# A change to a kernel

A Trainium2 kernel in Tile for eight cores. Each change is traced through the code before it is run; then its result is given, and at the end why.

## The inputs

From the reference program:

~~~python
D_MODEL = 1024
BATCH = 1
SEQ = 512
DEPTH = 1
DEC_BATCH = 1
DEC_SEQ = 1024
PAST_LEN = 128
HEAD_DIM = 64
H_A = 8
N_GROUPS_B = 3
HG_B = 4
H_B = N_GROUPS_B * HG_B
WINDOWS_B = (128, 512, 2048)
DILATIONS_B = (1, 4, 16)
BLK = 64
GRID_W = 64
WIN_ROWS = 8
WIN_COLS = 16
NUM_BUCKETS = 32
T5_MAX_DIST = 1024
D_FF = 4 * D_MODEL
EPS = 1e-6
NEG = -1e30
QA_W = H_A * HEAD_DIM
QB_W = H_B * HEAD_DIM
IN_W = 3 * QA_W + 3 * QB_W + 2 * D_MODEL
kernel_name = "hybrid_natten_dilated_encoder"
_drawn_inputs = setup_float32
def setup_float32(seed: int = 0) -> dict:
    key = jax.random.key(0)
    ks = jax.random.split(key, 16)
    f32 = jnp.float32
    def nrm(k, shape, scale):
        return jax.random.normal(k, shape, f32) * scale
    return {
        "x_prompt": nrm(ks[0], (BATCH, SEQ, D_MODEL), 1.0),
        "x_sample": nrm(ks[1], (DEC_BATCH, DEC_SEQ, D_MODEL), 1.0),
        "norm_mix": 1.0 + nrm(ks[2], (DEPTH, D_MODEL), 0.02),
        "w_in": nrm(ks[3], (DEPTH, D_MODEL, IN_W), D_MODEL ** -0.5),
        "q_norm_a": 1.0 + nrm(ks[4], (DEPTH, HEAD_DIM), 0.02),
        "k_norm_a": 1.0 + nrm(ks[5], (DEPTH, HEAD_DIM), 0.02),
        "q_norm_b": 1.0 + nrm(ks[6], (DEPTH, HEAD_DIM), 0.02),
        "k_norm_b": 1.0 + nrm(ks[7], (DEPTH, HEAD_DIM), 0.02),
        "rpb_a": nrm(ks[8], (DEPTH, H_A, 2 * WIN_ROWS - 1, 2 * WIN_COLS - 1), 0.1),
        "t5_bias": nrm(ks[9], (NUM_BUCKETS, H_B), 0.1),
        "w_branch_a": nrm(ks[10], (DEPTH, QA_W, D_MODEL), QA_W ** -0.5),
        "w_branch_b": nrm(ks[11], (DEPTH, HG_B * HEAD_DIM, D_MODEL), (HG_B * HEAD_DIM) ** -0.5),
        "w_out": nrm(ks[12], (DEPTH, D_MODEL, D_MODEL), D_MODEL ** -0.5),
        "norm_mlp": 1.0 + nrm(ks[13], (DEPTH, D_MODEL), 0.02),
        "w_up": nrm(ks[14], (DEPTH, D_MODEL, D_FF), D_MODEL ** -0.5),
        "w_down": nrm(ks[15], (DEPTH, D_FF, D_MODEL), D_FF ** -0.5),
    }
def setup_float32(seed=0):
    import zlib
    import numpy as np
    out = dict(_drawn_inputs(seed))
    spreads = {}
    factors = {'norm_mix': 8.0,
     'q_norm_a': 8.0,
     'k_norm_a': 8.0,
     'q_norm_b': 8.0,
     'k_norm_b': 8.0,
     'rpb_a': 6.992,
     't5_bias': 8.0,
     'norm_mlp': 8.609}
    for name, (base, spread) in spreads.items():
        noise = np.random.default_rng([zlib.crc32(name.encode()), seed]).standard_normal(out[name].shape)
        drawn = base * np.exp(spread * noise) if base else spread * noise
        out[name] = __import__('jax').numpy.asarray(drawn.astype(out[name].dtype))
    for name, factor in factors.items():
        out[name] = (out[name] * factor).astype(out[name].dtype)
    return out
def setup_inputs():
    return {k: jnp.asarray(v).astype(jnp.bfloat16) for k, v in setup_float32(0).items()}
~~~

## The kernel

This version passes the check below.

~~~python
from contextlib import ExitStack
import ml_dtypes
import numpy as np
import concourse.tile as tile
from concourse import bass, mybir
ACT = mybir.ActivationFunctionType
ALU = mybir.AluOpType
AX = mybir.AxisListType
F32 = mybir.dt.float32
BF = mybir.dt.bfloat16
F16 = mybir.dt.float16
EPS = 1e-6
NEG = -1e30
GROUPS = [list(range(8))]
NB = 6
SEQ_OF = [0, 0, 1, 1, 1, 1]
SEQ_BLOCKS = [[0, 1], [2, 3, 4, 5]]
Q1, Q2, K1, K2, Q0, QA, K0, KA, VA, V0, V1, V2 = [64 * i for i in range(12)]
SLOT_Q0, SLOT_QA = 4, 5
def input_shard_spec():
    return {"rpb_a": (None, ("core_a", "core_b", "hbm"), None, None)}
def _buckets(rel):
    half = 16
    ret = np.where(rel > 0, half, 0)
    n = np.abs(rel)
    max_exact = half // 2
    large = max_exact + (
        np.log(np.maximum(n, 1) / max_exact) / np.log(1024 / max_exact) * (half - max_exact)
    ).astype(np.int32)
    large = np.minimum(large, half - 1)
    return (ret + np.where(n < max_exact, n, large)).astype(np.int32)
def _t5_select(par):
    idx = np.arange(320)
    rel_own = 2 * (idx - 159)
    rel_oth = rel_own + 1 - 2 * par
    rel1 = 2 * (np.arange(512) - 255)
    rel2 = 2 * (np.arange(1024) - 511)
    cols = []
    for rel, dil in ((rel_own, 1), (rel_oth, 1), (rel1, 4), (rel2, 16)):
        valid = (rel % dil == 0) & (np.abs(rel) <= 64 * dil)
        m = np.zeros((33, len(rel)), np.float32)
        b = _buckets(rel)
        for j in range(len(rel)):
            m[b[j] if valid[j] else 32, j] = 1.0
        cols.append(m)
    return np.concatenate(cols, axis=1)
def _rpb_select(par):
    m = np.zeros((31, 192), np.float32)
    for role, k in enumerate((0, 1 - 2 * par, 2 * par - 1)):
        for i in range(64):
            dc = 2 * (i - 32) + k
            if abs(dc) <= 15:
                m[dc + 15, role * 64 + i] = 1.0
    return m
def _col_mask(par):
    m = np.zeros((128, 2, 2, 32), np.float32)
    a = np.arange(32)
    for qt in range(2):
        c = 2 * a + (par if qt == 0 else 1 - par)
        cs = np.clip(c - 8, 0, 48)
        for kt in range(2):
            kc = 2 * a + (par if kt == 0 else 1 - par)
            ok = (kc[None, :] >= cs[:, None]) & (kc[None, :] < cs[:, None] + 16)
            m[:, qt, kt, :] = np.tile(np.where(ok, 0.0, -NEG), (4, 1))
    return m
def _row_mask():
    m = np.zeros((128, 12), np.float32)
    for r in range(4):
        for rr in range(12):
            d = rr - 4 - r
            m[32 * r : 32 * r + 32, rr] = 0.0 if -4 <= d <= 3 else -NEG
    return m
def _flip_blocks():
    m = np.zeros((128, 128), np.float32)
    for r in range(4):
        for i in range(32):
            m[32 * r + 31 - i, 32 * r + i] = 1.0
    return m
def _bf(a):
    return np.ascontiguousarray(a).astype(ml_dtypes.bfloat16)
def kernel(tc, ins, outs):
    nc = tc.nc
    es = ExitStack()
    with es:
        _body(tc, nc, ins, outs, es)
def _body(tc, nc, ins, outs, es):
    xin = [ins["x_prompt"][0], ins["x_sample"][0]]
    w_in = ins["w_in"][0]
    eye = np.eye(128, dtype=np.float32)
    cst_c = nc.inline_tensor(_bf(np.stack([eye, -eye[::-1], -_flip_blocks()], axis=1)), name="c_mats")
    sel = np.zeros((2, 33, 2368), np.float32)
    for par in range(2):
        sel[par, :, 0:2176] = _t5_select(par)
        sel[par, 0:31, 2176:] = _rpb_select(par)
    sel_c = nc.inline_tensor(_bf(sel), name="c_sel")
    msk = np.stack(
        [np.concatenate([_col_mask(p).reshape(128, 128), _row_mask()], axis=1) for p in range(2)]
    ).astype(np.float32)
    msk_c = nc.inline_tensor(msk, name="c_msk")
    def ids(eng):
        pid = eng.snap(eng.partition_id())
        par = eng.snap(pid % 2)
        return pid, par
    pid_s, par_s = ids(nc.sync)
    oth_s = nc.sync.snap(1 - par_s)
    slot_s = nc.sync.snap(pid_s // 2)
    pid_a = nc.scalar.snap(nc.scalar.partition_id())
    slot_a = nc.scalar.snap(pid_a // 2)
    par_a = nc.scalar.snap(pid_a % 2)
    pid_g, par_g = ids(nc.gpsimd)
    slot_g = nc.gpsimd.snap(pid_g // 2)
    oth_g = nc.gpsimd.snap(1 - par_g)
    nc.scalar.preload_act_table_set("natural_log_exp_and_others")
    es.enter_context(nc.allow_non_contiguous_dma(reason="small strided parameter loads"))
    P = es.enter_context(tc.sbuf_pool(name="persist", bufs=1))
    W3 = es.enter_context(tc.sbuf_pool(name="small", bufs=3))
    M = es.enter_context(tc.sbuf_pool(name="main", bufs=1))
    PS = es.enter_context(tc.psum_pool(name="psum", bufs=1))
    class Ring:
        def __init__(self, *banks):
            self.banks, self.n = banks, 0
        def tile(self, shape, dtype, name):
            bank = self.banks[self.n % len(self.banks)]
            self.n += 1
            return PS.tile(shape, dtype, name=f"{name}{bank}", offset=2048 * bank)
    ps_mm, ps_s, ps_t, ps_v = Ring(0, 1, 2), Ring(3, 4), Ring(5, 6), Ring(7)
    SIZE = {F32: 4, BF: 2, F16: 2}
    class Region:
        def __init__(self, at, end):
            self.at, self.end = at, end
        def tile(self, shape, dtype, name):
            n = int(np.prod(shape[1:])) * SIZE[dtype]
            n = (n + 31) // 32 * 32
            t = M.tile(shape, dtype, name=name, offset=self.at)
            self.at += n
            assert self.at <= self.end, (name, self.at, self.end)
            return t
    K = 1024
    WAT = 164 * K
    mats = P.tile([128, 3, 128], BF, name="mats")
    identb, flip, flipb = mats[:, 0, :], mats[:, 1, :], mats[:, 2, :]
    identh = P.tile([128, 128], F16, name="identh")
    onesb = P.tile([128, 128], BF, name="onesb")
    nc.vector.memset(onesb[:], 1.0)
    gm_bf = P.tile([128, 2, 8], BF, name="gm_bf")
    gm = P.tile([128, 2, 8], F32, name="gm")
    gmix, gmlp = gm[:, 0, :], gm[:, 1, :]
    gq_bf = P.tile([128, 4], BF, name="gq_bf")
    gqk = P.tile([128, 2], F32, name="gqk")
    xT = P.tile([128, 8, 192], BF, name="xT")
    sig = P.tile([128, 16, 192], F16, name="sig")
    RA = P.tile([128, 4, 192], BF, name="RA")
    RB = P.tile([128, 4, 96], BF, name="RB")
    SAB = P.tile([128, 8, 192], BF, name="SAB")
    SA = SAB[0:64, :, :]
    SB = P.tile([128, 8, 96], BF, name="SB")
    R = Region(0, 36 * K)
    xg_ = {g0: R.tile([128, 2, 2, 1024], BF, f"xr{g0}") for g0 in (0, 2, 4)}
    Wq = R.tile([128, 8, 768], BF, "Wq")
    R = Region(36 * K, 60 * K)
    hT = [R.tile([128, 8, 512], F16, f"hT{i}") for i in range(3)]
    R = Region(WAT, WAT + 24 * K)
    t5sel = R.tile([33, 2368], BF, "t5sel")
    fsb = R.tile([1, 2176], BF, "fsb")
    msk_t = R.tile([128, 140], F32, "msk_t")
    rsb = R.tile([15, 192], BF, "rsb")
    rpbT = R.tile([31, 15], BF, "rpbT")
    t5s = R.tile([33, 3], BF, "t5s")
    nc.vector.memset(t5s[:], NEG)
    TT = R.tile([128, 1728], BF, "TT")
    FT = R.tile([128, 3, 12, 32], BF, "FT")
    zp = R.tile([96, 256], F32, "zp")
    zs = R.tile([96, 192], F32, "zs")
    R = Region(60 * K, 92 * K)
    wgate = [R.tile([128, 8, 512], BF, f"wgate{c}") for c in range(4)]
    R = Region(92 * K, WAT)
    QA_ = R.tile([128, 1536], F16, "QAz")
    QB = R.tile([128, 3, 768], F16, "QBz")
    KT = R.tile([128, 2, 1536], F16, "KT")
    VT = R.tile([128, 12, 256], F16, "VT")
    TAF = R.tile([128, 2, 3, 2, 4, 32], BF, "TAF")
    TAI = R.tile([128, 2, 3, 2, 4, 32], BF, "TAI")
    TB = R.tile([128, 1728], BF, "TB")
    S_t = [R.tile([128, 1280], F32, f"S{i}") for i in range(2)]
    P_t = [R.tile([128, 1344], F16, f"Pt{i}") for i in range(3)]
    PT_t = [R.tile([128, 8, 128], F16, f"PT{i}") for i in range(3)]
    sq_t = [R.tile([128, 512], F32, f"sq{i}") for i in range(3)]
    qn_t = [R.tile([128, 512], F16, f"qn{i}") for i in range(2)]
    PH_t = {r0: [R.tile([128, 2, 128], F16, f"PH{r0}_{i}") for i in range(1)] for r0 in (0, 96)}
    o_t = [R.tile([128, 128], F16, f"o{i}") for i in range(3)]
    for t in qn_t:
        nc.vector.memset(t[:], 0.0)
    nc.vector.memset(QA_[0:64, :], 0.0)
    nc.vector.memset(QB[64:128, 0:2, :], 0.0)
    nc.vector.memset(QB[0:64, 2, :], 0.0)
    xo_ = R.tile([96, 2, 1024], BF, "xo")
    xo = [xo_[:, e, :] for e in range(2)]
    xs = R.tile([96, 1024], F16, "xs")
    hTo = R.tile([128, 8, 192], F16, "hTo")
    R = Region(WAT, WAT + 24 * K)
    wa = R.tile([128, 4, 1024], BF, "wa")
    wb = R.tile([128, 2, 4, 1024], BF, "wb")
    rot = {}
    def nxt(lst):
        i = rot.get(id(lst), 0)
        rot[id(lst)] = i + 1
        return lst[i % len(lst)]
    wv = w_in.rearrange("(k p) c -> p k c", p=128)
    def load_x(g0, eng, par, oth):
        s = SEQ_OF[g0]
        b = g0 - SEQ_BLOCKS[s][0]
        view = xin[s].rearrange("(b i two) d -> two i b d", two=2, i=128)
        for o in range(2):
            eng.dma_start(
                out=xg_[g0][:, o, :, :],
                in_=view[bass.ds(par if o == 0 else oth, 1), :, b : b + 2, :].rearrange("o i b d -> (o i) b d"),
            )
    def wload(eng, off, base, idx):
        eng.dma_start(out=Wq[:, :, off : off + 64], in_=wv[:, :, bass.ds(idx * 64 + base, 64)])
    nc.sync.dma_start(out=mats[:], in_=cst_c[:, :, :])
    load_x(0, nc.sync, par_s, oth_s)
    for s, (lo, n) in enumerate(((0, 32), (32, 64))):
        view = xin[s].rearrange("(j p two) d -> j p (two d)", two=2, p=n)
        nc.scalar.dma_start(
            out=xo_[lo : lo + n, :, :].rearrange("p e d -> p (e d)"),
            in_=view[bass.ds(pid_a, 1), :, :].rearrange("j p d -> (j p) d"),
        )
    nc.scalar.dma_start(out=gm_bf[:, 0, :], in_=ins["norm_mix"][0].rearrange("(k p) -> p k", p=128))
    nc.scalar.dma_start(
        out=t5s[0:32, :],
        in_=ins["t5_bias"].rearrange("b (g s) -> s b g", g=3)[bass.ds(slot_a, 1), :, :].rearrange("o b g -> (o b) g"),
    )
    nc.scalar.dma_start(out=t5sel[:], in_=sel_c[bass.ds(par_a, 1), :, :].rearrange("o a b -> (o a) b"))
    for off, base in ((Q0, 1536), (K0, 2304), (V0, 3072), (Q1, 1536 + 256), (Q2, 1536 + 512), (K1, 2304 + 256),
                      (K2, 2304 + 512), (V1, 3072 + 256), (V2, 3072 + 512)):
        wload(nc.sync, off, base, slot_s)
    load_x(2, nc.sync, par_s, oth_s)
    colm = msk_t[:, 0:128].rearrange("p (a b) -> p a b", b=32)
    rowm = msk_t[:, 128:140]
    nc.vector.tensor_copy(gm[:, 0, :], gm_bf[:, 0, :])
    nc.vector.tensor_copy(identh[:], identb)
    msx = P.tile([128, 12], F32, name="msx")
    epsx = P.tile([128, 12], F32, name="epsx")
    rx = P.tile([128, 12], F32, name="rx")
    eps_t = P.tile([128, 1], F32, name="eps_t")
    nc.vector.memset(eps_t[:], EPS)
    def after(inst, prior, reason):
        tc.add_manual_dep(
            inst.ins, prior.ins.name,
            mybir.DependencyInfo(mybir.DependencyClass.Sync, mybir.DependencyReason.DATA),
            reason=reason,
        )
    def warm(n):
        pt = ps_v.tile([128, 512], F32, name="warm_ps")
        for _ in range(n):
            nc.tensor.matmul(
                pt[:], lhsT=onesb[:], rhs=onesb[:].unsqueeze(1).to_broadcast([128, 4, 128]), start=True, stop=True
            )
    def do_group(g0, prior=None):
        i0 = g0 // 2
        for kk in range(4):
            pt = ps_s.tile([128, 2, 512], BF, name="s_ps")
            for k2 in range(2):
                k = 2 * kk + k2
                for j in range(4):
                    tr = nc.tensor.transpose(
                        pt[:, k2, j * 128 : j * 128 + 128],
                        xg_[g0][:, j % 2, j // 2, k * 128 : k * 128 + 128],
                        identb,
                    )
                    if prior is not None and kk == 0:
                        after(tr, prior, "x arrives later")
            nc.scalar.activation(hT[i0][:, 2 * kk, :], pt[:, 0, :], ACT.Copy, scale=gmix[:, 2 * kk : 2 * kk + 1])
            nc.vector.tensor_scalar(
                hT[i0][:, 2 * kk + 1, :], pt[:, 1, :], gmix[:, 2 * kk + 1 : 2 * kk + 2], None, ALU.mult
            )
    def do_qkv(g, o, prior=None):
        t = 2 * g + o
        pos = t * 128
        h = hT[g // 2]
        hp = (t % 4) * 128
        ph = ps_mm.tile([128, 512], F32, name="mm_ps")
        if o == 0:
            pv = ps_mm.tile([128, 512], F32, name="mm_ps")
            for k in range(8):
                lhs = h[:, k, hp : hp + 128]
                mm = nc.tensor.matmul(ph[:], lhsT=lhs, rhs=Wq[:, k, 0:512], start=(k == 0), stop=(k == 7))
                if k == 0 and prior is not None:
                    after(mm, prior, "statistics first")
                mm = nc.tensor.matmul(pv[:, 0:256], lhsT=lhs, rhs=Wq[:, k, 512:768], start=(k == 0), stop=(k == 7))
            h0, nh, vsrc = 0, 8, pv[:, 0:256]
            heads = ph[:]
        else:
            for k in range(8):
                mm = nc.tensor.matmul(
                    ph[:, 0:320], lhsT=h[:, k, hp : hp + 128], rhs=Wq[:, k, 320:640], start=(k == 0), stop=(k == 7)
                )
                if k == 0 and prior is not None:
                    after(mm, prior, "weights arrive later")
            h0, nh, vsrc = 5, 3, ph[:, 192:320]
            heads = ph[:, 0:192]
        n = nh * 64
        sq = nxt(sq_t)
        nc.scalar.activation(sq[:, 0:n], heads, ACT.Square)
        ss = W3.tile([128, 8], F32, name="ss")
        nc.vector.tensor_reduce(
            ss[:, 0:nh], sq[:, 0:n].rearrange("p (h c) -> p h c", c=64), axis=AX.X, op=ALU.add
        )
        lq = W3.tile([128, 8], F32, name="lq")
        rq = W3.tile([128, 8], F32, name="rq")
        nc.scalar.activation(lq[:, 0:nh], ss[:, 0:nh], ACT.Ln, scale=1.0 / 64.0, bias=epsx[:, t : t + 1])
        nc.scalar.activation(rq[:, 0:nh], lq[:, 0:nh], ACT.Exp, scale=-0.5)
        nv = 256 if o == 0 else 128
        nc.scalar.activation(VT[:, t, 0:nv], vsrc, ACT.Copy, scale=rx[:, t : t + 1])
        qn = nxt(qn_t)
        nc.vector.tensor_tensor(
            qn[:, h0 * 64 : h0 * 64 + n].rearrange("p (h c) -> p h c", c=64),
            heads.rearrange("p (h c) -> p h c", c=64),
            rq[:, 0:nh].unsqueeze(2).to_broadcast([128, nh, 64]),
            op=ALU.mult,
        )
        pt = ps_t.tile([128, 4, 128], F16, name="t_ps")
        if o == 0:
            for i in range(4):
                nc.tensor.transpose(pt[:, i, :], qn[:, i * 128 : i * 128 + 128], identh[:])
            own_at = g * 128
            nc.scalar.activation(
                QB[0:64, 0:2, own_at : own_at + 128], pt[0:64, 0::2, :], ACT.Copy, scale=gqk[0:64, 0:1]
            )
            nc.vector.tensor_scalar(
                QB[64:128, 2, own_at : own_at + 128], pt[64:128, 0, :], gqk[64:128, 0:1], None, ALU.mult
            )
            nc.vector.tensor_scalar(QA_[64:128, pos : pos + 128], pt[64:128, 2, :], gqk[64:128, 1:2], None, ALU.mult)
            nc.scalar.copy(KT[:, :, pos : pos + 128], pt[:, 1::2, :])
        else:
            nc.tensor.transpose(pt[:, 0, :], qn[:, Q0 : Q0 + 128], identh[:])
            nc.tensor.transpose(pt[:, 1, :], qn[:, K0 : K0 + 128], identh[:])
            nc.vector.tensor_scalar(QA_[64:128, pos : pos + 128], pt[64:128, 0, :], gqk[64:128, 1:2], None, ALU.mult)
            nc.scalar.copy(KT[:, 1, pos : pos + 128], pt[:, 1, :])
        return mm
    msa = P.tile([96, 8, 2], F32, name="msa")
    for z, at, quads in ((zp, 128, (0,)), (zs, 32, (32, 64))):
        nc.gpsimd.memset(z[:], 0.0)
        for r in quads:
            nc.gpsimd.tensor_copy(z[r : r + 32, at + r : at + r + 32], identb[r : r + 32, r : r + 32])
    def own():
        mso = P.tile([96, 2], F32, name="mso")
        ro = P.tile([96, 2], F32, name="ro")
        for e in range(2):
            nc.scalar.activation(xs[:], xo[e], ACT.Square, scale=1.0 / 32.0, accum_out=mso[:, e : e + 1])
        with tc.manual_schedule(engines={mybir.EngineType.Pool}):
            for off, base in ((QA, 0), (KA, 512), (VA, 1024)):
                wload(nc.gpsimd, off, base, pid_g)
            for col, name in enumerate(("q_norm_b", "k_norm_b")):
                for lo in (0, 64):
                    nc.gpsimd.dma_start(
                        out=gq_bf[lo : lo + 64, col : col + 1], in_=ins[name][0].rearrange("(p o) -> p o", o=1)
                    )
            for col, name in enumerate(("q_norm_a", "k_norm_a")):
                nc.gpsimd.dma_start(
                    out=gq_bf[64:128, 2 + col : 3 + col], in_=ins[name][0].rearrange("(p o) -> p o", o=1)
                )
            with tc.collective(replica_groups=GROUPS, shared_outs=[msa[:]], sems=1) as cc:
                inc = cc.remote_dma_broadcast_einops(
                    msa[:], mso[:], remote_sem=cc.sems[0], repeat="R p e -> S p R e"
                )
                cc.wait_inc(cc.sems[0], inc, acquire=[msa[:]])
            load_x(4, nc.gpsimd, par_g, oth_g)
            nc.gpsimd.dma_start(out=msk_t[:], in_=msk_c[bass.ds(par_g, 1), :, :].rearrange("o a b -> (o a) b"))
            for t in PH_t[0] + PH_t[96] + P_t + o_t:
                nc.gpsimd.memset(t[:], 0.0)
            for c in (2, 3, 0, 1):
                nc.gpsimd.dma_start(out=wgate[c][:], in_=wv[:, :, 3840 + c * 512 : 3840 + c * 512 + 512])
        nc.sync.dma_start(out=rpbT[:], in_=ins["rpb_a"][0, 0].rearrange("r c -> c r"))
        lgo = P.tile([96, 2], F32, name="lgo")
        nc.scalar.activation(lgo[:], mso[:], ACT.Ln, bias=eps_t[0:96, :])
        nc.scalar.activation(ro[:], lgo[:], ACT.Exp, scale=-0.5)
        for e in range(2):
            pt = ps_t.tile([128, 8, 128], BF, name="t_ps")
            for k in range(8):
                nc.tensor.transpose(pt[:, k, 0:96], xo[e][:, k * 128 : k * 128 + 128], identb[0:96, 0:96])
            nc.vector.tensor_copy(xT[:, :, e * 96 : e * 96 + 96], pt[:, :, 0:96])
            nc.vector.tensor_scalar(xs[:], xo[e], ro[:, e : e + 1], None, ALU.mult)
            pt = ps_t.tile([128, 8, 128], F16, name="t_ps")
            for k in range(8):
                nc.tensor.transpose(pt[:, k, 0:96], xs[:, k * 128 : k * 128 + 128], identh[0:96, 0:96])
            nc.vector.tensor_tensor(
                hTo[:, :, e * 96 : e * 96 + 96],
                pt[:, :, 0:96],
                gmix.unsqueeze(2).to_broadcast([128, 8, 96]),
                op=ALU.mult,
            )
    def small_loads():
        nc.sync.dma_start(out=gm_bf[:, 1, :], in_=ins["norm_mlp"][0].rearrange("(k p) -> p k", p=128))
        nc.vector.scalar_tensor_tensor(
            gqk[:, 0:1], gq_bf[:, 0:1], -0.125, gq_bf[:, 1:2], op0=ALU.mult, op1=ALU.mult
        )
        nc.vector.scalar_tensor_tensor(
            gqk[64:128, 1:2], gq_bf[64:128, 2:3], -0.125, gq_bf[64:128, 3:4], op0=ALU.mult, op1=ALU.mult
        )
        nc.vector.tensor_copy(gm[:, 1, :], gm_bf[:, 1, :])
    par_v = nc.vector.snap(nc.vector.partition_id() % 2)
    oth_v = nc.vector.snap(1 - par_v)
    def stats():
        sp = ps_v.tile([128, 512], F32, name="stat_ps")
        for z, n, lo, step, hi in ((zp, 4, 0, 32, 128), (zs, 2, 4, 64, 64)):
            src = msa[:].rearrange("p (g j) e -> p j g e", j=n)
            cols = 16 // n
            for j in range(n):
                mm = nc.tensor.matmul(
                    sp[:, lo : lo + cols], lhsT=z[:, hi - step * j : hi - step * j + 128], rhs=src[:, j],
                    start=(j == 0), stop=(j == n - 1),
                )
        spv = sp[:, 0:12].rearrange("p (g e) -> p g e", e=2)
        msv = msx[:].rearrange("p (g o) -> p g o", o=2)
        for o, ix in enumerate((par_v, oth_v)):
            nc.vector.tensor_copy(msv[:, :, o : o + 1], spv[:, :, bass.ds(ix, 1)])
        nc.vector.tensor_scalar(epsx[:], msx[:], EPS, EPS, ALU.add, ALU.mult)
        lg = P.tile([128, 12], F32, name="lg")
        nc.scalar.activation(lg[:], msx[:], ACT.Ln, bias=eps_t[:])
        nc.scalar.activation(rx[:], lg[:], ACT.Exp, scale=-0.5)
        return mm
    fs = nc.dram_tensor("fs_scratch", [2176], BF)
    rs_d = nc.dram_tensor("rs_scratch", [15, 192], BF)
    def tables_a():
        for lo, n, g in ((0, 320, 0), (320, 320, 0), (640, 512, 1), (1152, 512, 2), (1664, 512, 2)):
            pt = ps_s.tile([128, 512], F32, name="s_ps")
            last = nc.tensor.matmul(pt[0:1, 0:n], lhsT=t5s[:, g : g + 1], rhs=t5sel[:, lo : lo + n], start=True, stop=True)
            nc.vector.tensor_copy(fsb[:, lo : lo + n], pt[0:1, 0:n])
        nc.sync.dma_start(out=fs[:].rearrange("(o n) -> o n", o=1), in_=fsb[:])
        def fsrc(off, dims):
            return bass.AP(tensor=fs, offset=off, ap=[[1, 128]] + dims)
        nc.sync.dma_start(out=TT[:, 448:832], in_=fsrc(640, [[1, 384]]))
        nc.sync.dma_start(out=TT[:, 832:1728], in_=fsrc(1152, [[1, 896]]))
        for lo, w, off in ((0, 32, 0), (64, 128, 32), (320, 32, 160), (384, 32, 0)):
            nc.sync.dma_start(
                out=TT[:, lo : lo + 2 * w].rearrange("p (a b) -> p a b", a=2), in_=fsrc(off, [[320, 2], [1, w]])
            )
        return last
    def tables_r():
        pt = ps_s.tile([128, 512], F32, name="s_ps")
        nc.tensor.matmul(pt[0:15, 0:192], lhsT=rpbT[:], rhs=t5sel[0:31, 2176:2368], start=True, stop=True)
        nc.vector.tensor_copy(rsb[:], pt[0:15, 0:192])
        nc.sync.dma_start(out=rs_d[:, :], in_=rsb[:])
        for r in range(4):
            for role in range(3):
                nc.sync.dma_start(
                    out=FT[32 * r : 32 * r + 32, role, :, :],
                    in_=bass.AP(tensor=rs_d, offset=(3 - r) * 192 + role * 64 + 1, ap=[[1, 32], [192, 12], [1, 32]]),
                )
    def tables_b():
        for lo in range(0, 1728, 512):
            n = min(512, 1728 - lo)
            pt = ps_s.tile([128, 512], F32, name="s_ps")
            nc.tensor.matmul(pt[:, 0:n], lhsT=flip, rhs=TT[:, lo : lo + n], start=True, stop=True)
            nc.scalar.copy(TB[:, lo : lo + n], pt[:, 0:n])
        for role in range(3):
            pt = ps_s.tile([128, 512], F32, name="s_ps")
            nc.tensor.matmul(
                pt[:, 0:384], lhsT=flipb, rhs=FT[:, role].rearrange("p a b -> p (a b)"), start=True, stop=True
            )
            for qt, kt in {0: ((0, 0), (1, 1)), 1: ((0, 1),), 2: ((1, 0),)}[role]:
                nc.vector.tensor_tensor(
                    TAF[:, qt, :, kt],
                    pt[:, 0:384].rearrange("p (d a b) -> p d a b", d=3, a=4),
                    colm[:, qt * 2 + kt, :].unsqueeze(1).unsqueeze(1).to_broadcast([128, 3, 4, 32]),
                    op=ALU.add,
                )
        for qt in range(2):
            for kt in range(2):
                nc.gpsimd.tensor_tensor(
                    TAI[:, qt, :, kt],
                    TAF[:, qt, :, kt],
                    rowm.rearrange("p (d a) -> p d a", d=3).unsqueeze(3).to_broadcast([128, 3, 4, 32]),
                    op=ALU.add,
                )
    def soft(S, P_, m, width):
        den = W3.tile([128, 1], F32, name="den")
        nc.scalar.activation(P_[:, 0:width], S[:, 0:width], ACT.Exp, bias=m, scale=-1.0, accum_out=den[:])
        rden = W3.tile([128, 1], F32, name="rden")
        nc.vector.reciprocal(rden[:], den[:])
        return rden
    def pv(chunks, copy, rden, lo):
        both = ps_v.tile([128, 128], F32, name="av_ps")
        av = both[:, 0:64]
        ot = both[:, 64:128].bitcast(F16)
        done = 0
        total = len(chunks)
        for c0 in range(0, total, 8):
            part = chunks[c0 : c0 + 8]
            pt = ps_t.tile([128, 8, 128], F16, name="t_ps")
            for i, (src, _, _) in enumerate(part):
                nc.tensor.transpose(pt[:, i, :], src, identh[:])
            PT = nxt(PT_t)
            rhs = []
            while len(rhs) < len(part):
                run = len(rhs)
                edge = part[run][1]
                end = run
                while end < len(part) and part[end][1] == edge:
                    end += 1
                if edge is None:
                    dst = PT
                    copy(PT[:, run:end, :], pt[:, run:end, :])
                    rhs += [PT[:, i, :] for i in range(run, end)]
                else:
                    assert end - run == 2
                    dst = nxt(PH_t[edge])
                    nc.vector.tensor_copy(dst[edge : edge + 32, :, :], pt[edge : edge + 32, run:end, :])
                    rhs += [dst[:, i, :] for i in range(2)]
            for i, (_, _, v) in enumerate(part):
                first = nc.tensor.matmul(av, lhsT=rhs[i], rhs=v, start=(done == 0), stop=(done == total - 1))
                done += 1
        o_ = nxt(o_t)
        nc.vector.tensor_scalar(o_[:, lo : lo + 64], av, rden[:], None, ALU.mult)
        nc.tensor.transpose(ot, o_[:], identh[:])
        return ot, first
    at_v = [
        [nc.vector.snap(par_v * 96 + s * 32), nc.vector.snap((1 - par_v) * 96 + s * 32)] for s in range(2)
    ]
    def send(copy, dst, av, lo, g, off):
        s = SEQ_OF[g]
        b = g - SEQ_BLOCKS[s][0]
        if s == 0:
            copy(
                dst[lo : lo + 64, 4 * b : 4 * b + 4, bass.ds(off, 32)],
                av[lo : lo + 64, :].rearrange("p (j c) -> p j c", j=4),
            )
        else:
            copy(
                dst[lo : lo + 64, 2 * b : 2 * b + 2, bass.ds(off, 64)],
                av[lo : lo + 64, :].rearrange("p (j c) -> p j c", j=2),
            )
    def attn_a(g, o):
        s = SEQ_OF[g]
        blocks = SEQ_BLOCKS[s]
        b, nb = g - blocks[0], len(blocks)
        lo_b, hi_b = max(b - 1, 0), min(b + 1, nb - 1)
        table = TAI if hi_b - lo_b == 2 else TAF
        width = (hi_b - lo_b + 1) * 256
        S = nxt(S_t)
        P_ = nxt(P_t)
        m = W3.tile([128, 4], F32, name="m")
        q = QA_[:, (2 * g + o) * 128 : (2 * g + o) * 128 + 128]
        bias = table[:, o].rearrange("p d k r c -> p (d k r c)")
        boff = (lo_b - b + 1) * 256
        base = (blocks[0] + lo_b) * 256
        for i, c0 in enumerate(range(0, width, 512)):
            n = min(512, width - c0)
            pt = ps_s.tile([128, 512], F32, name="s_ps")
            nc.tensor.matmul(pt[:, 0:n], lhsT=q, rhs=KT[:, 1, base + c0 : base + c0 + n], start=True, stop=True)
            nc.vector.tensor_tensor_reduce(
                S[:, c0 : c0 + n], pt[:, 0:n], bias[:, boff + c0 : boff + c0 + n], 1.0,
                3.0e38 if i == 0 else m[:, i - 1 : i], ALU.add, ALU.min, m[:, i : i + 1],
            )
        rden = soft(S, P_, m[:, i : i + 1], width)
        chunks = []
        for c in range(width // 128):
            chunks.append((P_[:, c * 128 : c * 128 + 128], None, VT[:, base // 128 + c, 0:64]))
        av, first = pv(chunks, nc.scalar.copy, rden, 0)
        send(nc.vector.tensor_copy, SA, av, 0, g, at_v[s][o])
        return first
    def attn_b(g):
        s = SEQ_OF[g]
        blocks = SEQ_BLOCKS[s]
        b, nb = g - blocks[0], len(blocks)
        has_p, has_n = b > 0, b < nb - 1
        S = nxt(S_t)
        P_ = nxt(P_t)
        m = W3.tile([128, 4], F32, name="m")
        q1, q0, q2 = (QB[:, i, g * 128 : g * 128 + 128] for i in range(3))
        k1 = k2 = KT[:, 0, :].rearrange("p (g o i) -> p g o i", o=2, i=128)
        k0 = KT[:, 1, :].rearrange("p (g o i) -> p g o i", o=2, i=128)
        T0, T1, T2 = TB[:, 0:448], TB[:, 448:832], TB[:, 832:1728]
        B0 = blocks[0]
        chunks = []
        n2 = nb * 128
        pt = ps_s.tile([128, 512], F32, name="s_ps")
        nc.tensor.matmul(pt[:, 0:n2], lhsT=q2, rhs=k2[:, B0 : B0 + nb, 0, :], start=True, stop=True)
        c2 = 128 * (3 - b)
        nc.vector.tensor_tensor_reduce(
            S[:, 0:n2], pt[:, 0:n2], T2[:, c2 : c2 + n2], 1.0, 3.0e38, ALU.add, ALU.min, m[:, 0:1]
        )
        for i in range(nb):
            chunks.append((P_[:, i * 128 : i * 128 + 128], None, VT[:, 2 * (B0 + i), 192:256]))
        off = n2
        lb, hb = max(b - 1, 0), min(b + 1, nb - 1)
        n1 = (hb - lb + 1) * 128
        pt = ps_s.tile([128, 512], F32, name="s_ps")
        nc.tensor.matmul(pt[:, 0:n1], lhsT=q1, rhs=k1[:, B0 + lb : B0 + hb + 1, 0, :], start=True, stop=True)
        c1 = (lb - b + 1) * 128
        nc.vector.tensor_tensor_reduce(
            S[:, off : off + n1], pt[:, 0:n1], T1[:, c1 : c1 + n1], 1.0, m[:, 0:1], ALU.add, ALU.min, m[:, 1:2]
        )
        for i in range(hb - lb + 1):
            chunks.append((P_[:, off + i * 128 : off + i * 128 + 128], None, VT[:, 2 * (B0 + lb + i), 128:192]))
        off += n1
        pt = ps_s.tile([128, 512], F32, name="s_ps")
        at = 0
        c0 = 64 if has_n else 0
        halo = []
        if not has_n:
            nc.tensor.matmul(pt[:, 0:64], lhsT=q0, rhs=k0[:, g - 1, :, 96:128], start=True, stop=True)
            halo.append((0, 96, g - 1))
            at = 64
        nc.tensor.matmul(pt[:, at : at + 256], lhsT=q0, rhs=k0[:, g, :, :], start=True, stop=True)
        main = off + at
        at += 256
        if has_n:
            nc.tensor.matmul(pt[:, at : at + 64], lhsT=q0, rhs=k0[:, g + 1, :, 0:32], start=True, stop=True)
            halo.append((at, 0, g + 1))
            at += 64
            if has_p:
                nc.tensor.matmul(pt[:, at : at + 64], lhsT=q0, rhs=k0[:, g - 1, :, 96:128], start=True, stop=True)
                halo.append((at, 96, g - 1))
                at += 64
        nc.vector.tensor_tensor_reduce(
            S[:, off : off + at], pt[:, 0:at], T0[:, c0 : c0 + at], 1.0, m[:, 1:2], ALU.add, ALU.min, m[:, 2:3]
        )
        for o in range(2):
            chunks.append((P_[:, main + o * 128 : main + o * 128 + 128], None, VT[:, 2 * g + o, 64:128]))
        for c, r0, gg in halo:
            for o in range(2):
                at0 = off + c + 32 * o - r0
                chunks.append((P_[:, at0 : at0 + 128], r0, VT[:, 2 * gg + o, 64:128]))
        rden = soft(S, P_, m[:, 2:3], off + at)
        av, first = pv(chunks, nc.vector.tensor_copy, rden, 64)
        send(nc.scalar.copy, SB, av, 64, g, 32 * s)
    def load_branch():
        after(nc.gpsimd.memset(wb[:], 0.0), late, "not urgent")
        nc.sync.dma_start(out=wa[:], in_=ins["w_branch_a"][0].rearrange("(p q) c -> p q c", q=4))
        for hd in range(4):
            for e in range(2):
                at = 32 * hd + 16 * e
                nc.sync.dma_start(
                    out=wb[at : at + 16, e, :, :],
                    in_=ins["w_branch_b"][0, hd * 64 : hd * 64 + 64, :].rearrange("(p q) c -> p q c", q=4),
                )
    def gates(c, prior=None):
        for m in range(4):
            pm = ps_mm.tile([128, 512], F32, name="mm_ps")
            for k in range(8):
                mm = nc.tensor.matmul(
                    pm[:, 0:192], lhsT=wgate[c][:, k, m * 128 : m * 128 + 128], rhs=hTo[:, k, :],
                    start=(k == 0), stop=(k == 7),
                )
                if prior is not None and k == 0:
                    after(mm, prior, "fill the exchange")
            nc.scalar.activation(sig[:, c * 4 + m, :], pm[:, 0:192], ACT.Tanh, scale=0.5)
    warm(26)
    do_group(0)
    own()
    warm(6)
    tables_a()
    st = stats()
    small_loads()
    do_qkv(0, 1, st)
    do_qkv(1, 1, st)
    tables_r()
    mm = do_qkv(0, 0, st)
    do_group(2, mm)
    do_qkv(1, 0, st)
    mm = do_qkv(2, 0)
    do_group(4, mm)
    do_qkv(2, 1)
    tables_b()
    do_qkv(3, 0)
    attn_a(0, 0)
    late = do_qkv(3, 1)
    attn_a(0, 1)
    do_qkv(4, 0)
    attn_a(1, 0)
    attn_b(0)
    do_qkv(5, 0)
    attn_a(1, 1)
    attn_b(1)
    do_qkv(4, 1)
    attn_a(2, 0)
    attn_a(2, 1)
    attn_b(2)
    do_qkv(5, 1)
    load_branch()
    w_up = ins["w_up"][0].rearrange("(k p) c -> p k c", p=128)
    w_dn = ins["w_down"][0].rearrange("(k p) c -> p k c", p=128)
    R = Region(0, 60 * K)
    up = [R.tile([128, 8, 512], BF, f"up{c}") for c in range(7)]
    for c in range(7):
        nc.sync.dma_start(out=up[c][:], in_=w_up[:, :, c * 512 : c * 512 + 512])
    ps_mm.banks, ps_v.banks = (0, 1), (7, 2)
    for g in (3, 4, 5):
        attn_b(g)
    split = "R (p q) S f -> S (R p) q f"
    with tc.collective(replica_groups=GROUPS, shared_outs=[RB[:], RA[:]], sems=2) as cc:
        inc = cc.remote_dma_broadcast_einops(
            RB[:], SB[64:128], remote_sem=cc.sems[0], rearrange=split, sizes={"q": 4}
        )
        cc.wait_inc(cc.sems[0], inc, acquire=[RB[:]])
        for g in (3, 4, 5):
            for o in range(2):
                late = attn_a(g, o)
        inc = cc.remote_dma_broadcast_einops(RA[:], SA, remote_sem=cc.sems[1], rearrange=split, sizes={"q": 4})
        cc.wait_inc(cc.sems[1], inc, acquire=[RA[:]])
    for c in (2, 3, 0, 1):
        gates(c, late if c == 1 else None)
    R = Region(60 * K, 92 * K)
    wo = R.tile([128, 8, 1024], BF, "wo")
    dn = [R.tile([128, 4, 1024], BF, f"dn{c}") for c in range(2)]
    nc.sync.dma_start(out=wo[:], in_=ins["w_out"][0].rearrange("(k p) c -> p k c", p=128))
    R = Region(92 * K, 148 * K)
    up.append(R.tile([128, 8, 512], BF, "up7"))
    dn += [R.tile([128, 4, 1024], BF, f"dn{c}") for c in range(2, 8)]
    R = Region(148 * K, WAT)
    x1 = R.tile([128, 8, 192], F32, "x1")
    mg = R.tile([128, 8, 192], BF, "mg")
    xg = R.tile([128, 8, 192], BF, "xg")
    t1_t = [R.tile([128, 192], F32, f"t1{i}") for i in range(3)]
    t2_t = [R.tile([128, 192], F32, f"t2{i}") for i in range(2)]
    R = Region(WAT, WAT + 24 * K)
    u = R.tile([128, 32, 192], BF, "u")
    ys_t = [R.tile([96, 2, 256], BF, f"ys{i}") for i in range(2)]
    rr = R.tile([128, 192], F32, "rr")
    rr0 = R.tile([128, 192], F32, "rr0")
    x2_t = [R.tile([128, 192], BF, f"x2{i}") for i in range(2)]
    yb_t = x2_t
    gate_dma = None
    t2 = Region(56 * K, 60 * K).tile([128, 8, 192], BF, "t2")
    for m in range(8):
        cs = slice(m * 128, m * 128 + 128)
        pb = ps_mm.tile([128, 512], F32, name="mm_ps")
        for e in range(2):
            for q in range(4):
                nc.tensor.matmul(
                    pb[:, e * 96 : e * 96 + 96], lhsT=wb[:, e, q, cs], rhs=RB[:, q, :], start=(e == 0 and q == 0),
                    stop=(e == 1 and q == 3), skip_group_check=True,
                )
        nc.vector.scalar_tensor_tensor(t2[:, m, :], sig[:, 8 + m, :], 1.0, pb[:, 0:192], op0=ALU.add, op1=ALU.mult)
    for m in range(8):
        cs = slice(m * 128, m * 128 + 128)
        pa = ps_s.tile([128, 512], F32, name="s_ps")
        for q in range(4):
            mm = nc.tensor.matmul(pa[:, 0:192], lhsT=wa[:, q, cs], rhs=RA[:, q, :], start=(q == 0), stop=(q == 3))
            if gate_dma is None:
                gate_dma = mm
        t1 = nxt(t1_t)
        nc.vector.scalar_tensor_tensor(t1[:], sig[:, m, :], 1.0, pa[:, 0:192], op0=ALU.add, op1=ALU.mult)
        (nc.vector if m % 4 == 3 else nc.gpsimd).tensor_tensor(mg[:, m, :], t1[:], t2[:, m, :], op=ALU.add)
    bulk = [(up[7], w_up[:, :, 7 * 512 : 8 * 512])]
    bulk += [(dn[c], w_dn[:, c * 4 : c * 4 + 4, :]) for c in range(8)]
    for dst, src in bulk:
        d = nc.sync.dma_start(out=dst[:], in_=src)
        after(d, gate_dma, "after the exchange")
    pms = ps_v.tile([128, 192], F32, name="av_ps")
    for m in range(8):
        pm = ps_mm.tile([128, 512], F32, name="mm_ps")
        for k in range(8):
            nc.tensor.matmul(
                pm[:, 0:192], lhsT=wo[:, k, m * 128 : m * 128 + 128], rhs=mg[:, k, :], start=(k == 0), stop=(k == 7)
            )
        nc.vector.scalar_tensor_tensor(x1[:, m, :], pm[:, 0:192], 0.5, xT[:, m, :], op0=ALU.mult, op1=ALU.add)
        nc.scalar.activation(xg[:, m, :], x1[:, m, :], ACT.Copy, scale=gmlp[:, m : m + 1])
        x2 = nxt(x2_t)
        nc.scalar.activation(x2[:], x1[:, m, :], ACT.Square)
        nc.tensor.matmul(pms[:], lhsT=onesb[:], rhs=x2[:], start=(m == 0), stop=(m == 7))
    nc.vector.tensor_scalar(rr0[:], pms[:], 1.0 / 1024.0, EPS, ALU.mult, ALU.add)
    nc.vector.reciprocal(rr[:], rr0[:])
    for m in range(32):
        wt = up[m // 4]
        pm = (ps_mm if m % 2 else ps_s).tile([128, 512], F32, name="mm_ps" if m % 2 else "s_ps")
        for k in range(8):
            nc.tensor.matmul(
                pm[:, 0:192], lhsT=wt[:, k, (m % 4) * 128 : (m % 4) * 128 + 128], rhs=xg[:, k, :],
                start=(k == 0), stop=(k == 7),
            )
        rl = nxt(t1_t)
        nc.scalar.activation(rl[:], pm[:, 0:192], ACT.Relu)
        nc.vector.tensor_tensor(u[:, m, :], rl[:], pm[:, 0:192], op=ALU.mult)
    R = Region(0, 56 * K)
    ya = [R.tile([96, 8, 512], BF, f"ya{c}") for c in range(3)] + [R.tile([96, 8, 256], BF, f"ya{c}") for c in (3, 4)]
    outv = [
        outs[0][0].rearrange("(j p two) c -> two p j c", two=2, p=32),
        outs[1][0].rearrange("(j p two) c -> two p j c", two=2, p=64),
    ]
    def down(m, t0, n):
        pm = (ps_mm if m % 2 else ps_s).tile([128, 512], F32, name="mm_ps" if m % 2 else "s_ps")
        for k in range(32):
            nc.tensor.matmul(
                pm[:, 0:n], lhsT=dn[k // 4][:, k % 4, m * 128 : m * 128 + 128], rhs=u[:, k, t0 : t0 + n],
                start=(k == 0), stop=(k == 31),
            )
        yt = nxt(t2_t)
        nc.vector.tensor_tensor(yt[:, 0:n], pm[:, 0:n], rr[:, t0 : t0 + n], op=ALU.mult)
        yb = nxt(yb_t)
        nc.vector.tensor_tensor(yb[:, 0:n], yt[:, 0:n], x1[:, m, t0 : t0 + n], op=ALU.add)
        pt = ps_t.tile([128, 2, 128], BF, name="t_ps")
        for e in range(n // 96):
            nc.tensor.transpose(pt[0:96, e, :], yb[:, e * 96 : e * 96 + 96], identb)
        return pt
    def store(e, pc, src, lo, n, s):
        (nc.sync if s else nc.scalar).dma_start(
            out=outv[s][e][:, :, pc * 256 : pc * 256 + 256], in_=src[lo : lo + n, :, :]
        )
    with tc.collective(replica_groups=GROUPS, shared_outs=[y[:] for y in ya], sems=5) as cc:
        def share(i, src):
            dst = ya[i][:]
            inc = cc.remote_dma_broadcast_einops(dst, src, remote_sem=cc.sems[i], repeat="R p f -> S p R f")
            cc.wait_inc(cc.sems[i], inc, acquire=[dst])
        for pc in range(3):
            ys = nxt(ys_t)
            for h in range(2):
                pt = down(2 * pc + h, 0, 192)
                nc.scalar.copy(ys[:, :, h * 128 : h * 128 + 128], pt[0:96, :, :])
            share(pc, ys[:].rearrange("p e c -> p (e c)"))
            for e in range(2):
                for s, (lo, n) in enumerate(((0, 32), (32, 64))):
                    store(e, pc, ya[pc][:, :, e * 256 : e * 256 + 256], lo, n, s)
        ys = nxt(ys_t)
        for e in range(2):
            for h in range(2):
                pt = down(6 + h, 96 * e, 96)
                nc.scalar.copy(ys[:, e, h * 128 : h * 128 + 128], pt[0:96, 0, :])
            share(3 + e, ys[:, e, :])
            for s, (lo, n) in enumerate(((0, 32), (32, 64))):
                store(e, 3, ya[3 + e], lo, n, s)
~~~

## The check

Each version is built for the chip and then run in the instruction-level simulator with its race detector on. The run must end, and the outputs must be finite and agree with the reference within bounds. A version can fail by a data race, a semaphore race, a deadlock, NaN or inf, wrong values, a read of memory that it has not written, or a refusal by the build. The simulator fills memory that was never written with NaN and refuses most reads of bytes that still belong to an earlier tile. Tile gives a tile its slot at its first write; tiles of one tag take their slots in the order in which the code first writes them, while other ready work may be reordered; a deadlock over slots is found when the kernel is built. The race detector takes semaphore waits and drains, with what follows from them, as order. Queue order serves between TensorE's matmuls and transposes, except in the row-tile case below; on another engine it does not order a compute instruction's write after an earlier compute instruction's read, whatever the distance. It also counts as data races, when nothing orders them, two engines on one PSUM bank and 32-partition quadrant, reads included; two matmuls from different row tiles of one tiling mode into one bank and quadrant; and two Pool instructions in which different Q7 cores both read or both write the same 16 partitions, the cores being counted from each operand's start partition. A wait on an engine's compute instruction covers its earlier compute instructions. Most reads of SBUF or PSUM bytes last written under another tensor's name are refused, padding included.

## Change 1, to the kernel above

~~~diff
--- before.py
+++ after.py
@@ -346,8 +346,10 @@
     def own():
         mso = P.tile([96, 2], F32, name="mso")
         ro = P.tile([96, 2], F32, name="ro")
-        for e in range(2):
-            nc.scalar.activation(xs[:], xo[e], ACT.Square, scale=1.0 / 32.0, accum_out=mso[:, e : e + 1])
+        nc.scalar.activation(xs[:], xo[0], ACT.Square, scale=1.0 / 32.0, accum_out=mso[:, 0:1])
+        nc.vector.tensor_tensor_reduce(
+            S_t[0][0:96, 0:1024], xo[1], xo[1], 1.0 / 1024.0, 0.0, ALU.mult, ALU.add, mso[:, 1:2]
+        )
         with tc.manual_schedule(engines={mybir.EngineType.Pool}):
             for off, base in ((QA, 0), (KA, 512), (VA, 1024)):
                 wload(nc.gpsimd, off, base, pid_g)
@@ -390,18 +392,19 @@
                 gmix.unsqueeze(2).to_broadcast([128, 8, 96]),
                 op=ALU.mult,
             )
-    def small_loads():
+    def small_loads(st):
         nc.sync.dma_start(out=gm_bf[:, 1, :], in_=ins["norm_mlp"][0].rearrange("(k p) -> p k", p=128))
-        nc.vector.scalar_tensor_tensor(
+        g0 = nc.vector.scalar_tensor_tensor(
             gqk[:, 0:1], gq_bf[:, 0:1], -0.125, gq_bf[:, 1:2], op0=ALU.mult, op1=ALU.mult
         )
+        after(g0, st, "loads arrive later")
         nc.vector.scalar_tensor_tensor(
             gqk[64:128, 1:2], gq_bf[64:128, 2:3], -0.125, gq_bf[64:128, 3:4], op0=ALU.mult, op1=ALU.mult
         )
         nc.vector.tensor_copy(gm[:, 1, :], gm_bf[:, 1, :])
     par_v = nc.vector.snap(nc.vector.partition_id() % 2)
     oth_v = nc.vector.snap(1 - par_v)
-    def stats():
+    def stats(prior):
         sp = ps_v.tile([128, 512], F32, name="stat_ps")
         for z, n, lo, step, hi in ((zp, 4, 0, 32, 128), (zs, 2, 4, 64, 64)):
             src = msa[:].rearrange("p (g j) e -> p j g e", j=n)
@@ -411,6 +414,8 @@
                     sp[:, lo : lo + cols], lhsT=z[:, hi - step * j : hi - step * j + 128], rhs=src[:, j],
                     start=(j == 0), stop=(j == n - 1),
                 )
+                if lo == 0 and j == 0:
+                    after(mm, prior, "projections first")
         spv = sp[:, 0:12].rearrange("p (g e) -> p g e", e=2)
         msv = msx[:].rearrange("p (g o) -> p g o", o=2)
         for o, ix in enumerate((par_v, oth_v)):
@@ -422,10 +427,12 @@
         return mm
     fs = nc.dram_tensor("fs_scratch", [2176], BF)
     rs_d = nc.dram_tensor("rs_scratch", [15, 192], BF)
-    def tables_a():
+    def tables_a(prior):
         for lo, n, g in ((0, 320, 0), (320, 320, 0), (640, 512, 1), (1152, 512, 2), (1664, 512, 2)):
             pt = ps_s.tile([128, 512], F32, name="s_ps")
             last = nc.tensor.matmul(pt[0:1, 0:n], lhsT=t5s[:, g : g + 1], rhs=t5sel[:, lo : lo + n], start=True, stop=True)
+            if lo == 0:
+                after(last, prior, "statistics first")
             nc.vector.tensor_copy(fsb[:, lo : lo + n], pt[0:1, 0:n])
         nc.sync.dma_start(out=fs[:].rearrange("(o n) -> o n", o=1), in_=fsb[:])
         def fsrc(off, dims):
@@ -651,13 +658,12 @@
     do_group(0)
     own()
     warm(6)
-    tables_a()
-    st = stats()
-    small_loads()
-    do_qkv(0, 1, st)
-    do_qkv(1, 1, st)
+    do_qkv(0, 1)
+    st = stats(do_qkv(1, 1))
+    small_loads(st)
+    tables_a(st)
+    mm = do_qkv(0, 0, st)
     tables_r()
-    mm = do_qkv(0, 0, st)
     do_group(2, mm)
     do_qkv(1, 0, st)
     mm = do_qkv(2, 0)
~~~

### Trace

1. The hunks, in order.
   - `own()`: the second Square pass on ScalarE becomes a VectorE `tensor_tensor_reduce` from `xo[1]` into `S_t[0][0:96, 0:1024]`, accumulating into `mso[:, 1:2]`.
   - `small_loads(st)`: the first `gqk` write gains an edge on `st`.
   - `stats(prior)`: the first matmul of `zp` gains an edge on `prior`. It touches bank 7, `msa`, `msx`, `epsx` and `rx`.
   - `tables_a(prior)`: its first matmul (`lo == 0`) gains an edge on `prior`. It touches banks 3 and 4 and `fsb`.
   - Call order: `do_qkv(0, 1)` and `do_qkv(1, 1)` now come before `stats`, `small_loads` and `tables_a`. `do_qkv(0, 0, st)` comes before `tables_r()`.

2. The new reduction: are its operands legal? Both inputs are bf16 in SBUF starting at partition 0, so they start in the same quadrant, and the output also starts at partition 0. The output is 1024 of the 1280 columns of an fp32 tile. The argument order matches the call in `attn_a`: scale, seed, two operations, accumulator. The value is the sum of x·x/1024 seeded with 0.0. The Square pass it replaces gave the sum of (x/32)², the same quantity. Values agree.

3. Does the scratch in `S_t[0]` disturb anything? The rows 0 to 95 are written under the name S0 and read by nobody before `attn_a(0, 0)`, where `nxt(S_t)` returns S0 and rewrites columns 0 to 511 before `soft` reads them. That is a write after a write on VectorE, which Tile tracks by tile. The `xs` buffer now receives one Square pass and then the `tensor_scalar` writes, also tracked. `mso` columns 0 and 1 come from two engines, and the broadcast and the `lgo` Ln read both columns after them in program order. This hunk closes.

4. The edges in `small_loads` and `tables_a`: can they form a cycle? `st` is the last matmul of `stats`. It needs `msa`, `zp`, `zs` and, through `prior`, the last matmul of `do_qkv(1, 1)`. Nothing before that matmul takes an edge from `st` any longer, because `do_qkv(0, 1)` and `do_qkv(1, 1)` are called with `prior=None`. The matmuls of `do_qkv(1, 1)` need `hT[0]` and `Wq`, from `do_group(0)` and the sync loads. No cycle appears among the matmuls.

5. The moved calls: who writes what `do_qkv(0, 1)` reads? With g=0, o=1: t=1, pos=128, hp=128. `ph` is bank 0. The eight matmuls read `hT[0]`, written by `do_group(0)`, and `Wq[:, k, 320:640]`, that is KA is left out and columns Q0 (256) through V0 lie in part there. By the list, Q0 is 256, QA 320, K0 384, KA 448, VA 512 and V0 576, so 320:640 covers QA, K0, KA, VA and V0.

6. Correction of step 5: the offset line reads `Q1, Q2, K1, K2, Q0, QA, K0, KA, VA, V0, V1, V2`, and `wload` for QA, KA and VA is issued in `own()`, the others at the top, so all of 320:640 is written before `do_qkv`. The projection operands close. The transposes read `qn[:, 256:384]` and `qn[:, 384:512]`; `qn_t` is zeroed by memset and columns 320 to 511 are filled, so they close too.

7. The next read in the same call is the statistics. The lines are `nc.scalar.activation(lq[:, 0:nh], ss[:, 0:nh], ACT.Ln, scale=1.0 / 64.0, bias=epsx[:, t : t + 1])` and `nc.scalar.activation(VT[:, t, 0:nv], vsrc, ACT.Copy, scale=rx[:, t : t + 1])`. With t=1 they read `epsx[:, 1:2]` and `rx[:, 1:2]`. Is either written earlier in the code? `epsx = P.tile(...)` and `rx = P.tile(...)` only name the tiles. The only writers are `nc.vector.tensor_scalar(epsx[:], ...)` and the final Exp into `rx[:]`, both inside `stats`.

8. In the new call order `stats(do_qkv(1, 1))` evaluates its argument first, so the body of `stats` is traced after both `do_qkv(0, 1)` and `do_qkv(1, 1)`. Tile derives its dependencies from the access history in the order the code emits instructions. The Ln of t=1 therefore has no earlier write of `epsx` to depend on, and the later write in `stats` becomes a write after that read, held behind it. The order is not merely missing but fixed the wrong way round. For g=1, t=3, the same holds for columns 3.

9. Could the scheduler move `stats` ahead of the reads? No: the write-after-read edge on `epsx` and `rx` forbids it, and the new `prior` edge also puts the first statistics matmul behind the last matmul of `do_qkv(1, 1)`. The edge named "projections first" delays only matmuls; it leaves the readers inside `do_qkv` where they are.

10. The same test for `gqk`: `do_qkv(0, 1)` runs `tensor_scalar(QA_[64:128, pos : pos + 128], pt[64:128, 0, :], gqk[64:128, 1:2], ...)`. Its only writers are in `small_loads`, now called later. `gqk[64:128, 1:2]` is likewise read before any write, a third unwritten operand.

11. Remaining calls. `tables_a(st)` fills `TT` and `fsb` before `tables_b`, and `tables_r()` after `do_qkv(0, 0, st)` writes `FT` before it is read. The banks 3 and 4 follow their ring. `do_qkv(0, 0, st)` runs after `stats` and `small_loads` and reads written columns.

12. Weighing. The riskless parts are the reduction and the edges. The certain fault on every schedule is that `epsx`, `rx` and `gqk` are read by the two early projections before their first write; these are persistent tiles whose bytes no other instruction fills. The first met is the Ln bias at `epsx[:, 1:2]`. NaN would follow from such bytes, but the read itself is the earlier event; a builder that rejects a read of a tile without a slot would be another face of the same fault. The forecast is a failure as a read of memory never written.

Verdict before the run: it reads memory that it has not written, or goes out of bounds (chance of passing: 3 in 100).

### Result

The version read memory that it had not written, or went out of bounds.

~~~text
concourse.bass_interp.WorkerFailure: Worker process crashed during simulation: 1 (exit code 1), 2 (exit code 1), 3 (exit code 1), 4 (exit code 1), 5 (exit code 1), 6 (exit code 1), 7 (exit code 1), 8 (exit code 1)
Worker 1 raised RuntimeError: Attempt to read data for sbuf tensor rx_207 (id: 72) accessed memory that's uninitialized
(The other workers' errors are in this exception's `raised`, and on stderr.)
~~~

## Trying a fix

Steps 7 and 8 found it: the refused tensor `rx_207` is the tile `rx`, scale of the `VT` copies in `do_qkv(0, 1)` and `do_qkv(1, 1)`. A repair must let `stats` and `small_loads` write `rx`, `epsx` and `gqk` between those calls' matmuls and these reads.

~~~diff
--- before.py
+++ after.py
@@ -275,5 +275,5 @@
                 hT[i0][:, 2 * kk + 1, :], pt[:, 1, :], gmix[:, 2 * kk + 1 : 2 * kk + 2], None, ALU.mult
             )
-    def do_qkv(g, o, prior=None):
+    def qkv_parts(g, o, prior=None):
         t = 2 * g + o
         pos = t * 128
@@ -307,4 +307,5 @@
             ss[:, 0:nh], sq[:, 0:n].rearrange("p (h c) -> p h c", c=64), axis=AX.X, op=ALU.add
         )
+        yield mm
         lq = W3.tile([128, 8], F32, name="lq")
         rq = W3.tile([128, 8], F32, name="rq")
@@ -338,5 +339,7 @@
             nc.vector.tensor_scalar(QA_[64:128, pos : pos + 128], pt[64:128, 0, :], gqk[64:128, 1:2], None, ALU.mult)
             nc.scalar.copy(KT[:, 1, pos : pos + 128], pt[:, 1, :])
-        return mm
+        yield mm
+    def do_qkv(g, o, prior=None):
+        return list(qkv_parts(g, o, prior))[-1]
     msa = P.tile([96, 8, 2], F32, name="msa")
     for z, at, quads in ((zp, 128, (0,)), (zs, 32, (32, 64))):
@@ -659,7 +662,9 @@
     own()
     warm(6)
-    do_qkv(0, 1)
-    st = stats(do_qkv(1, 1))
+    early = [qkv_parts(g, 1) for g in (0, 1)]
+    st = stats([next(p) for p in early][-1])
     small_loads(st)
+    for p in early:
+        next(p)
     tables_a(st)
     mm = do_qkv(0, 0, st)
~~~

The two early projections now emit their matmuls, squares and sums first; their reads of `epsx`, `rx` and `gqk` follow the writers. Banks 0 and 1 stay held across `stats`, which uses bank 7, and the next projection takes bank 2 and then bank 0, whose readers are already emitted. Two of three `ss` slots are held. The remaining risk is a fault hidden in the new reduction or the moved tables; none is visible. Chance of passing: 88 in 100.

The patched version passed the check.

The run confirms that the patched version passes; it was not run on a chip. The patch cures the fault and gives up no part of the change: both early projections' matmuls are still emitted ahead of `stats`. "A repair must let" is too strong: the fault needs only that the writers be emitted before the reads. The place behind the matmuls is what keeps the change's order for `stats`; `small_loads` could stand ahead of the matmuls too, without its edge on `st`. No run tested the reduction or the moved tables alone.

## Why change 1 failed

Tile takes dependencies from the order in which the code emits instructions, so a read emitted ahead of its tile's only writer does not wait for that write. Before the change the calls of `stats()` and `small_loads()` stood ahead of `do_qkv(0, 1, st)`, which gave these reads their writers.

The values on a chip would be wrong as well: by the code, V would be scaled by whatever bytes stood in `rx`. Not run on a chip.

The trace in hindsight. Steps 7 and 8 decided it, and step 10 found the same fault in `gqk`. Step 12 is false in one sentence, "The first met is the Ln bias at `epsx[:, 1:2]`"; the message names `rx`. The V copy needs only `vsrc` and `rx`, while the Ln also needs `ss` from the Square and the reduction, so the copy was likely ready sooner. Step 5 is false where it says "KA is left out". Its list of offsets is right: QA is 320, K0 384, KA 448, VA 512, V0 576, and all five lie in 320:640, as that step's own end says. Step 6 calls itself a correction but changes no offset. Step 4 is false where it takes all of `Wq` for `do_qkv(1, 1)` from the sync loads: the QA, KA and VA columns come from `wload(nc.gpsimd, off, base, pid_g)` in `own()`. Those loads take no edge from `st`, so its finding of no cycle stands.

To carry over. When calls are reordered, list every tile that the moved calls read and check that the write each read needs is still emitted earlier, since a dependency edge on a matmul does not move those reads.
